# A change to a kernel

A Trainium2 kernel in raw Bass. Each change is traced through the code before it is run; then its result is given, and at the end why.

## The inputs

From the reference program:

~~~python
D_MODEL = 1024
BATCH = 1
SEQ = 512
DEPTH = 2
N_MIXERS = 2
SB_HEADS = 16
SB_HEAD_DIM = D_MODEL // SB_HEADS
Q_BLOCK = 128
HG_EXPAND = 128
HG_HEADS = D_MODEL // HG_EXPAND
HG_KEY_DIM = HG_EXPAND
HG_VAL_DIM = D_MODEL // HG_HEADS
HG_CHUNK = 64
D_FF = 4 * D_MODEL
N_SB = (DEPTH + N_MIXERS - 1) // N_MIXERS
N_HG = DEPTH // N_MIXERS
EPS = 1e-6
CHUNK = 64
CONV_K = 4
GLA_HEADS = 4
GLA_DK = 64
GLA_DV = 128
GLA_QK = GLA_HEADS * GLA_DK
GLA_WIDTH = GLA_HEADS * GLA_DV
GLA_GATE_RANK = 16
GLA_GATE_TEMP = 16.0
DIFF_HEADS = 4
DIFF_DH = 64
DIFF_DV = 2 * DIFF_DH
DIFF_QK = DIFF_HEADS * 2 * DIFF_DH
DIFF_WIDTH = DIFF_HEADS * DIFF_DV
MIX_WIDTH = GLA_WIDTH + DIFF_WIDTH
GLA_CONV_WIDTH = 2 * GLA_QK + GLA_WIDTH
SPLIT_SIZES = (GLA_QK, GLA_QK, GLA_WIDTH, GLA_GATE_RANK, GLA_WIDTH,
               DIFF_QK, DIFF_QK, DIFF_WIDTH, DIFF_WIDTH)
IN_WIDTH = 2 * GLA_QK + 2 * GLA_WIDTH + GLA_GATE_RANK + 2 * DIFF_QK + 2 * DIFF_WIDTH
_drawn_inputs = setup_inputs
def setup_inputs(seed=0):
    out = dict(first_inputs(seed))
    for name, value in second_inputs(seed + 1).items():
        if name != "x":
            out[name + "_2"] = value
    return out
def setup_inputs(seed=0):
    import zlib
    import numpy as np
    out = dict(_drawn_inputs(seed))
    spreads = {}
    factors = {'norm_gains': 2.988,
     'sb_q_gain': 8.0,
     'sb_k_gain': 8.0,
     'hg_norm_gain': 8.0,
     'b_ada_2': 3.701,
     'norm_g_2': 8.0,
     'w_gk_2': 3.286,
     'b_gk_2': 8.0,
     'gla_norm_g_2': 8.0,
     'qn_g_2': 8.0,
     'kn_g_2': 8.0,
     'lam_q1_2': 8.0,
     'lam_k1_2': 8.0,
     'lam_q2_2': 6.952,
     'lam_k2_2': 8.0,
     'diff_norm_g_2': 8.0}
    for name, (base, spread) in spreads.items():
        noise = np.random.default_rng([zlib.crc32(name.encode()), seed]).standard_normal(out[name].shape)
        drawn = base * np.exp(spread * noise) if base else spread * noise
        out[name] = __import__('jax').numpy.asarray(drawn.astype(out[name].dtype))
    for name, factor in factors.items():
        out[name] = (out[name] * factor).astype(out[name].dtype)
    return out
~~~

## The kernel

This version passes the check below. Parts that the changes do not touch are left out, as marked.

~~~python
import math
from contextlib import ExitStack
import numpy as np
import concourse.bass as bass
from concourse import mybir
P = 128
SEQ = 512
D_MODEL = 1024
KT = D_MODEL // P
ST = SEQ // P
D_FF = 4 * D_MODEL
FH = D_FF // 2 // P
# ... lines 13 to 16 left out
DH = 64
# ... lines 18 to 51 left out
M_ONES, M_HEADS, M_ID, M_KEEP = range(4)
N_MATS = M_KEEP + ST
LEVELS = [64, 32, 16, 8, 4, 2, 1]
NL = len(LEVELS) + 1
def vector_columns():
    at, n = {}, 0
    for name, width in [("ng00", KT), ("ng01", KT), ("ng10", KT), ("ng11", KT), ("qg", 1), ("kg", 1), ("hgg", 1),
                        ("c", KT)]:
        at[name] = n
        n += width
    for l in range(2):
        for name, width in [("norm_g", KT), ("b_ada", MOD_TILES), ("conv", 4 * KT), ("b_gk", 2), ("gla_g", 1),
                            ("qn", 1), ("kn", 1), ("diff_g", 1), ("lam", 4)]:
            at[f"{name}{l}"] = n
            n += width
    return at, n
VC, NVEC = vector_columns()
class At:
    def __init__(self, rep, j=None, body=0):
        if isinstance(j, int):
            rep, j = rep + j * body, None
        self.rep, self.j, self.body = rep, j, body
    def __add__(self, k):
        return At(self.rep + k, self.j, self.body)
    def of(self, mul, add=0):
        v = self.rep * mul + add
        return v if self.j is None else self.j * (self.body * mul) + v
# ... lines 79 to 81 left out
    def map(self, mul, add=0):
        return At(self.rep * mul + add, self.j, self.body * mul)
def build_program(nc, stream, ada_w, x_in, vecs_in, mats_in, lvmask_in, wgk_in, y_out):
    with ExitStack() as ctx:
        def sb(name, shape, dt):
            return ctx.enter_context(nc.sbuf_tensor(name, shape, dt))
        def psum(name, shape):
            return ctx.enter_context(nc.psum_tensor(name, shape, F32))
        def sem(name):
            return ctx.enter_context(nc.semaphore(name))
        x = sb("x", [P, KT, SEQ], F32)
        h_hi = sb("h_hi", [P, KT, SEQ], F32R)
        h_lo = sb("h_lo", [P, KT, SEQ], F32R)
        raw = sb("raw", [P, RAW, KT, P], F32)
        w_hi = sb("w_hi", [P, 2, KT, P], F32R)
        w_lo = sb("w_lo", [P, 2, KT, P], F32R)
        a_hi0 = sb("a_hi0", [P, KT, SEQ], F32R)
        a_lo0 = sb("a_lo0", [P, KT, SEQ], F32R)
        vecs = sb("vecs", [P, NVEC], F32)
        mats = sb("mats", [P, N_MATS, P], F32)
        lvmask = sb("lvmask", [P, NL, P], I32)
        mod = sb("mod", [P, 2, MOD_TILES], F32)
# ... lines 104 to 109 stand in the diff
            pass
        scr2 = sb("scr2", [P, 16, SEQ], F32)
        def a_hi(k):
            return a_hi0[:, k] if k < KT else a_hi1[:, k - KT]
        def a_lo(k):
            return a_lo0[:, k] if k < KT else a_lo1[:, k - KT]
        ps_g = [psum(f"ps_g{i}", [P, SEQ]) for i in range(2)]
        ps_zt = ctx.enter_context(nc.psum_tensor("ps_zt", [P, 4, SEQ], F32))
        ps_z, ps_t = [ps_zt[:, i] for i in range(3)], ps_zt[:, 3]
        ps_o = psum("ps_o", [P, SEQ])
        ps_s = psum("ps_s", [P, SEQ])
        vecs_in_sem, mats_in_sem, late_in = sem("vecs_in_sem"), sem("mats_in_sem"), sem("late_in")
        x_in_sem = [sem(f"x_in{k}") for k in range(KT)]
        raw_in = [sem(f"raw_in{i}") for i in range(RAW)]
        whi_ready = sem("whi_ready")
        wlo_ready = sem("wlo_ready")
        tile_used = sem("tile_used")
        x_ready = sem("x_ready")
        xsq_ready = sem("xsq_ready")
        acc_ready = sem("acc_ready")
        acc_zero = sem("acc_zero")
        nstat_ready = sem("nstat_ready")
        nln_done = sem("nln_done")
        nrstd_ready = sem("nrstd_ready")
        h_tmp = sem("h_tmp")
# ... lines 135 to 141 stand in the diff
        def ev(name):
            if name not in s:
                s[name] = sem(name)
            return s[name]
        def vec(name, k=0):
            return vecs[:, VC[name] + k:VC[name] + k + 1]
        def raw_slot(t):
            return t.rep % (RAW - 1) if t.rep < T_ATT_O else (t.rep - T_ATT_O) % RAW
        def raw_count(t):
            if t.rep < T_ATT_O:
                ring, before, n = RAW - 1, 0, t.rep
            else:
                ring, n = RAW, t.rep - T_ATT_O
                before = T_ATT_O // (RAW - 1) if raw_slot(t) < RAW - 1 else 0
            v = 16 * (before + n // ring + 1)
            return v if t.j is None else t.j * (16 * (t.body // ring)) + v
        def split_hi(act, t):
            act.wait_ge(raw_in[raw_slot(t)], raw_count(t))
            if t.rep >= 2:
                act.wait_ge(tile_used, t.of(1, -1))
            nc.scalar.activation(w_hi[:, t.rep % 2], raw[:, raw_slot(t)], ACT.Copy).then_inc(whi_ready, 1)
        def split_lo(pool, t):
            pool.wait_ge(whi_ready, t.of(1, 1))
            pool.wait_ge(wlo_ready, t.v)
            for i in range(0, KT, 2):
                ks = slice(i, i + 2)
                ins = nc.gpsimd.tensor_tensor(w_lo[:, t.rep % 2, ks], raw[:, raw_slot(t), ks],
                                              w_hi[:, t.rep % 2, ks].bitcast(F32), ALU.subtract)
            ins.then_inc(wlo_ready, 1)
        def split_lo_dve(dve, t):
            dve.wait_ge(whi_ready, t.of(1, 1))
            dve.wait_ge(wlo_ready, t.v)
            nc.vector.tensor_tensor(w_lo[:, t.rep % 2], raw[:, raw_slot(t)], w_hi[:, t.rep % 2].bitcast(F32),
                                    ALU.subtract).then_inc(wlo_ready, 1)
        def gemm(pe, t, o, rhs, kts, first, last, waits=None, free=None):
# ... lines 177 to 180 left out
            for n, (k, kk) in enumerate(kts):
                if waits is not None:
                    waits(pe, k, 0)
                nc.tensor.matmul(bank[:], w_hi[:, t.rep % 2, kk], rhs(k)[0], start=(first and n == 0), stop=False)
            for k, kk in kts:
                if waits is not None:
# ... lines 187 to 195 left out
            return h_hi[:, k], h_lo[:, k]
        def a_rhs(k):
            return a_hi(k), a_lo(k)
        ALL = [(k, k) for k in range(KT)]
        H1, H2 = ALL[:KT // 2], ALL[KT // 2:]
        def absolute(dst, src):
            return nc.vector.tensor_scalar(dst.bitcast(I32), src.bitcast(I32), 0x7FFFFFFF, None, ALU.bitwise_and)
        def early_hi(act, n, k, gain):
            act.activation(h_hi[:, k], x[:, k], ACT.Copy, scale=gain(k)).then_inc(hhi_ready, 1)
        def early_lo(dve, n, k, gain):
            dve.wait_ge(hhi_ready, KT * n + k + 1)
            nc.vector.scalar_tensor_tensor(h_lo[:, k], x[:, k], gain(k), h_hi[:, k].bitcast(F32), ALU.mult,
                                           ALU.subtract).then_inc(h_ready, 1)
        def rstd_act(act, n, power=-0.5):
            act.wait_ge(nstat_ready, n + 1)
            act.activation(rstd_x, ps_s[:], ACT.Ln, bias=small[:, 0:1], scale=1.0 / D_MODEL).then_inc(nln_done, 1)
            act.wait_ge(nln_done, n + 1)
            act.activation(rstd_x, rstd_x, ACT.Exp, scale=power).then_inc(nrstd_ready, 1)
        def clear_acc(dve, n):
            dve.wait_ge(nstat_ready, n + 1)
            nc.vector.memset(acc[:], 0.0).then_inc(acc_zero, 1)
            dve.wait_ge(acc_zero, n + 2)
        rstd_x = scr[:, 16]
# ... lines 219 to 224 stand in the diff
            nc.tensor.matmul(ps_s[:], mats[:, M_ONES], acc[:], start=True, stop=True).then_inc(nstat_ready, 1)
        def norm_act(act, n, shift):
            rstd_act(act, n)
            for k in range(KT):
                act.wait_ge(h_tmp, KT * (n - 4) + k + 1)
                act.activation(h_hi[:, k], tmp_x[k % 2], ACT.Identity, bias=shift(k)).then_inc(hhi_ready, 1)
        def norm_dve(dve, n, gain, shift, tiles_before):
            dve.wait_ge(nrstd_ready, n + 1)
            nc.vector.memset(acc[:], 0.0).then_inc(acc_zero, 1)
            dve.wait_ge(tile_used, tiles_before)
            for k in range(KT):
                if k >= 2:
                    lo_part(dve, n, k - 2, shift)
                dve.wait_ge(h_ready, KT * n + max(k - 1, 0))
                nc.vector.scalar_tensor_tensor(tmp_x[k % 2], x[:, k], gain(k), rstd_x, ALU.mult,
                                               ALU.mult).then_inc(h_tmp, 1)
            lo_part(dve, n, KT - 2, shift)
            lo_part(dve, n, KT - 1, shift)
            dve.wait_ge(acc_zero, n + 2)
        def lo_part(dve, n, k, shift):
            dve.wait_ge(hhi_ready, KT * n + k + 1)
            hi = h_hi[:, k].bitcast(F32)
            nc.vector.scalar_tensor_tensor(h_lo[:, k], tmp_x[k % 2], shift(k), hi, ALU.add,
                                           ALU.subtract).then_inc(h_ready, 1)
# ... lines 249 to 251 left out
        def resid_dve(dve, t, d, r, q, gate=None, squares=True, down=False, nxt=None):
# ... lines 253 to 259 left out
            elif gate is None:
# ... lines 261 to 271 left out
        def square_act(act, d, r, q, nxt=None):
# ... lines 273 to 277 left out
            act.activation(xsq[q.rep % 2], x[:, d.v], ACT.Square).then_inc(xsq_ready, 1)
        def prologue_act(act):
            c3 = small[:, 16:24]
            act.wait_ge(matr_ready, 3)
# ... lines 282 to 285 left out
            act.activation(c3, small[:, 24:32], ACT.Exp).then_inc(csil_act, 1)
        def blocks(ap, n):
            return ap.rearrange("p (b n) -> p b n", n=n)
        class Unit:
            def __init__(self, name, mat, width, sq, rstd):
                self.mat, self.width, self.sq, self.rstd = mat, width, sq, rstd
                self.sq_ready, self.stat_ready = sem(name + "_sq_ready"), sem(name + "_stat_ready")
                self.ln_done, self.rstd_ready = sem(name + "_ln_done"), sem(name + "_rstd_ready")
            def act_square(self, act, n, src):
                if n.rep:
                    act.wait_ge(self.stat_ready, n.v)
                act.activation(self.sq, src, ACT.Square).then_inc(self.sq_ready, 1)
            def pe_stat(self, pe, n):
                pe.wait_ge(self.sq_ready, n.of(1, 1))
                if n.rep:
                    pe.wait_ge(self.ln_done, n.v)
                nc.tensor.matmul(ps_s[:], mats[:, self.mat], self.sq, start=True,
                                 stop=True).then_inc(self.stat_ready, 1)
            def act_rstd(self, act, n, used, k):
                act.wait_ge(self.stat_ready, n.of(1, 1))
                if n.rep:
                    act.wait_ge(used, k)
                act.activation(self.rstd, ps_s[:], ACT.Ln, bias=small[:, 0:1],
# ... lines 309 to 314 stand in the diff
                self.src_ready, self.turned, self.done = (sem(name + "_src_ready"), sem(name + "_turned"),
                                                          sem(name + "_done"))
            def pe(self, pe, n, src, ready=None, free=None):
                pe.wait_ge(*(ready or (self.src_ready, n.of(1, 1))))
                if n.rep:
                    pe.wait_ge(self.done, n.v)
                if free:
                    pe.wait_ge(*free)
                for i in range(ST):
                    ins = nc.tensor.transpose(self.bank[:, i * P:(i + 1) * P], src[:, i * P:(i + 1) * P],
                                              mats[:, M_ID])
                ins.then_inc(self.turned, 1)
            def dve(self, dve, n, dst):
                dve.wait_ge(self.turned, n.of(1, 1))
                nc.vector.tensor_copy(dst, self.bank[:]).then_inc(self.done, 1)
        class LogSig:
            def __init__(self, name, buf):
                self.buf = buf
                self.abs_ready, self.exp_done = sem(name + "_abs_ready"), sem(name + "_exp_done")
                self.ln_ready, self.ready = sem(name + "_ln_ready"), sem(name + "_ready")
            def dve_abs(self, dve, n, src):
                if n.rep:
                    dve.wait_ge(self.ready, n.v)
                absolute(self.buf, src).then_inc(self.abs_ready, 1)
# ... lines 339 to 343 left out
            def dve_min(self, dve, n, src, dst):
                dve.wait_ge(self.ln_ready, n.of(1, 1))
                return nc.vector.scalar_tensor_tensor(dst, src, 0.0, self.buf, ALU.min,
                                                      ALU.subtract).then_inc(self.ready, 1)
# ... lines 348 to 354 left out
        att_unit = Unit("att", M_HEADS, DH, sq_b, rstd_b)
# ... lines 356 to 364 left out
        def att_z(pe, a, j):
# ... lines 366 to 371 left out
            for h in range(2):
                rows = slice(DH * h, DH * h + DH)
# ... lines 374 to 376 left out
        def att_wt(pe, a, j):
            pe.wait_ge(wexp_ready, unit(a, j, 1))
            for h in range(2):
                for i in range(j + 1):
                    ins = nc.tensor.transpose(z_bank[Z_SIDE[j]][:, h, P * i:P * i + P], e_b[j][:, h, P * i:P * i + P],
                                              mats[:, M_ID])
            ins.then_inc(wt_turned, 1)
        def att_pv(pe, b):
# ... lines 385 to 387 left out
            for i in range(ST):
                for h in range(2):
                    ins = nc.tensor.matmul(ps_o[DH * h:DH * h + DH, P * i:SEQ],
                                           vtok[b.rep % 2][:, P * i + DH * h:P * i + DH * h + DH],
# ... lines 392 to 394 left out
        def att_pe(pe, g, a, b):
# ... lines 396 to 411 left out
            if waits:
                norm_pe(pe, 0)
                nc.tensor.matmul(ps_t[:, 0:4], mats[:, M_ONES], sml[:, 52:56], start=True, stop=True
# ... lines 415 to 418 left out
            if g: att_unit.pe_stat(pe, g.map(2))
# ... lines 420 to 426 left out
            if g: att_unit.pe_stat(pe, g.map(2, 1))
# ... lines 428 to 455 left out
        def att_act(act, g, a, b):
# ... lines 457 to 467 left out
            if g:
# ... lines 469 to 473 left out
                att_unit.act_square(act, g.map(2), qn[g.rep % 2])
# ... lines 475 to 478 left out
            if g:
                act.wait_ge(au_ready, t.of(1, 2))
                att_unit.act_square(act, g.map(2, 1), kn[g.rep % 2])
# ... lines 482 to 490 left out
        def att_unit_dve(dve, a, j):
# ... lines 492 to 497 left out
            keep = mats[:, M_KEEP:M_KEEP + ST].rearrange("p i t -> p (i t)")[:, SEQ - w:SEQ]
# ... lines 499 to 502 left out
            nc.vector.tensor_tensor(e[:, :, 0:w], z, e[:, :, 0:w], ALU.subtract).then_inc(arg_ready, 1)
# ... lines 504 to 508 left out
        def att_olo_dve(dve, b):
            dve.wait_ge(ohi_ready, b.of(1, 1))
            nc.vector.tensor_tensor(a_lo0[:, b.v], ps_o[:], a_hi0[:, b.v].bitcast(F32),
                                    ALU.subtract).then_inc(olo_ready, 1)
# ... lines 513 to 587 left out
        ada_in = [sem(f"ada_in{i}") for i in range(ADA)]
# ... lines 589 to 610 left out
        def modulation_dve(dve, i):
            slot = i.rep % ADA
            dve.wait_ge(ada_in[slot], (i.rep // ADA + 1) * 16 if i.j is None else i.j * 16 + (i.rep // ADA * 16 + 16))
# ... lines 614 to 620 left out
        def modulation_pe(pe, i, col):
            pe.wait_ge(ada_part, i.of(1, 1))
            nc.tensor.matmul(ps_t[:, bass.ds(col.v, 1)], ada_sum[:, i.rep % ADA], mats[:, M_ONES, 0:1], start=True,
# ... lines 624 to 650 left out
        def ffn_act(act, m, T, n, R, Q, nxt=None):
            for half in range(2):
                for quarter in (2 * half, 2 * half + 1):
                    dst = a_hi0 if quarter % 2 == 0 else a_hi1
                    for j in quarter_loop(act, m, quarter):
                        for k in range(4):
# ... lines 657 to 671 left out
                            act.activation(dst[:, At(k, j, 4).v], r_b[k % 2], ACT.Square).then_inc(ahi_ready, 1)
# ... lines 673 to 695 left out
        def ffn_dve(dve, m, T, n, R, Q, nxt=None):
            dve.wait_ge(nrstd_ready, n + 1)
            clear_acc(dve, n)
            for half in range(2):
                for quarter in (2 * half, 2 * half + 1):
                    hi, lo = (a_hi0, a_lo0) if quarter % 2 == 0 else (a_hi1, a_lo1)
                    for j in quarter_loop(dve, m, quarter):
                        for k in range(4):
# ... lines 704 to 713 left out
                            nc.vector.tensor_tensor(lo[:, at], s_b[k % 2], hi[:, at].bitcast(F32),
                                                    ALU.subtract).then_inc(a_ready, 1)
# ... lines 716 to 735 left out
        h_ls, h_turn, h_unit = LogSig("h_ls", ls_b), Turn("h_v", ps_t), Unit("h_unit", M_ONES, P, hsq_b, hrstd_b)
# ... lines 737 to 745 left out
        ORDER_HG = [NL - 1] + list(range(NL - 1))
# ... lines 747 to 800 left out
        def hg_pe(pe, g, a, b):
# ... lines 802 to 814 left out
            if b: h_unit.pe_stat(pe, b)
# ... lines 816 to 868 left out
        def hg_act(act, g, a, b):
# ... lines 870 to 875 left out
            if b:
                act.wait_ge(hpv_ready, b.of(1, 1))
                act.wait_ge(holo_ready, b.v)
                h_unit.act_square(act, b, ps_o[:])
# ... lines 880 to 904 left out
        def hg_front_dve(dve, g, part, stage=0):
# ... lines 906 to 928 left out
            if part == 0:
# ... lines 930 to 934 left out
                nc.vector.tensor_tensor(kf_b, lf_b, bank, ALU.subtract).then_inc(hkf_ready, 1)
# ... lines 936 to 938 left out
                for i in range(ST):
                    ts = slice(P * i, P * i + P)
                    nc.vector.tensor_tensor_scan(bb[par][:, ts], mats[:, M_ONES], lf_b[:, ts], 0.0, ALU.mult,
# ... lines 942 to 944 left out
                nc.vector.tensor_tensor(cc[par], bb[par], kf_b, ALU.subtract).then_inc(hc_ready, 1)
# ... lines 946 to 979 left out
        def hg_sel_dve(dve, a, n):
# ... lines 981 to 986 left out
            dst, src, mask = blocks(sd_b, P), blocks(ps_z[n % 3][:], P), lvmask[:, ORDER_HG[n]]
            shape = [P, ST, P]
            if n:
                w = LEVELS[ORDER_HG[n]]
                dst, src = (v.rearrange("p i (b n) -> p i b n", n=2 * w)[:, :, :, w:2 * w] for v in (dst, src))
                mask, shape = blocks(mask, 2 * w)[:, :, w:2 * w], [P, ST, P // (2 * w), w]
            nc.vector.copy_predicated(dst, mask.unsqueeze(1).to_broadcast(shape), src).then_inc(hsel_done, 1)
        def hg_dve(dve, g, a, b):
# ... lines 995 to 1019 left out
            if b:
                dve.wait_ge(hohi_ready, b.of(1, 1))
                nc.vector.tensor_tensor(a_lo0[:, b.v], ot_b, a_hi0[:, b.v].bitcast(F32),
                                        ALU.subtract).then_inc(holo_ready, 1)
# ... lines 1024 to 1043 left out
        def hg_d_pool(pool, a, l):
# ... lines 1045 to 1047 left out
            if l == 7:
                n = SEQ // P - 1
                nc.gpsimd.tensor_tensor(blocks(d[:, 0:n * P], P), blocks(c[:, 0:n * P], P),
                                        b[:, P - 1:n * P:P].unsqueeze(2).to_broadcast([P, n, P]),
                                        ALU.subtract).then_inc(hdk_ready, 1)
# ... lines 1053 to 1056 left out
            nc.gpsimd.tensor_tensor(d[:, :, w:2 * w], b[:, :, w:2 * w], ref, ALU.subtract).then_inc(hd_ready, 1)
            nc.gpsimd.tensor_tensor(d[:, :, 0:w], c[:, :, 0:w], ref, ALU.subtract).then_inc(hdk_ready, 1)
# ... lines 1059 to 1061 left out
        ITEMS = [("gla", p) for p in range(GLA_PAIRS)] + [("diff", h) for h in range(DIFF_HEADS)]
        FIRST_TILE = {it: 1 + 6 * it[1] if it[0] == "gla" else 1 + 6 * GLA_PAIRS + 4 * it[1] for it in ITEMS}
        OWN = {"gla": {}, "diff": {1: [("evac", 0)], 2: [("stat", "q")], 3: [("evac", 1)], 4: [("stat", "k")],
                                   5: [("evac", 2)], 6: [("turn", "v")], 7: [("evac", 3)],
                                   8: [("ln", 3), ("evac2", 3), ("exp", 3)], 9: [("evac3", 3)]}}
        for _c in range(4):
            OWN["gla"].setdefault(2 * _c + 1, []).extend([("taps", _c), ("evac", _c)])
# ... lines 1069 to 1071 left out
        for _i in (1, 3, 5, 7, 9):
            OWN["gla"][_i].sort(key=lambda s: ("taps", "evac2", "evac").index(s[0]))
        for _c in range(4, 6):
            OWN["gla"].setdefault(2 * _c + 1, []).append(("evac", _c))
            OWN["gla"].setdefault(2 * _c + 2, []).extend([("ln", _c), ("evac2", _c), ("exp", _c)])
            OWN["gla"].setdefault(2 * _c + (3 if _c == 4 else 2), []).insert(0 if _c == 4 else 3, ("evac3", _c))
        BACK = {("gla", "gla"): {0: [("decay",)], 1: [("decay2",)], 2: [("turn", 0)], 4: [("turn", 1)],
                                 6: [("turn", "k")], 8: [("update",)], 10: [("read",), ("square", 0)],
                                 11: [("stat", 0), ("square", 1)], 12: [("olo", 0)], 13: [("stat", 1)],
                                 14: [("olo", 1)]},
                ("gla", "diff"): {0: [("decay",)], 1: [("decay2",), ("turn", 0)], 2: [("turn", 1)],
                                  3: [("turn", "k")], 4: [("update",)], 6: [("read",), ("square", 0)],
                                  7: [("stat", 0), ("square", 1)], 8: [("olo", 0)], 9: [("stat", 1)],
                                  10: [("olo", 1)]},
                ("diff", "diff"): {0: [("scores", 0)], 1: [("scores", 1)], 2: [("attn", 0), ("scores", 2)],
                                   4: [("attn", 1), ("scores", 3)], 5: [("attn", 2)], 7: [("attn", 3)],
                                   8: [("pv",), ("square", "o")], 9: [("stat", "o")], 10: [("olo", "o")]}}
        DRAIN = [[(0, 0, 3)], [(1, 0, 3)], [(0, 3, 5)], [(1, 3, 4)], [(1, 4, 5)], [(0, 5, 6)], [],
                 [], [(1, 5, 6), (0, 6, 7)], [(1, 6, 7)]]
        def schedule():
# ... lines 1092 to 1094 left out
            for it in ITEMS + [None]:
                n = 0 if it is None else (12 if it[0] == "gla" else 8)
# ... lines 1097 to 1103 left out
                if before:
                    back = BACK[before[0], it[0] if it else "diff"]
# ... lines 1106 to 1111 left out
                if it is None:
# ... lines 1113 to 1116 left out
                            steps += [("out",) + d for d in DRAIN[i]]
                before = it
            return steps
        STEPS = schedule()
        STATS = [s[1:] for s in STEPS if s[0] == "stat"]
        TURNS = [s[1:] for s in STEPS if s[0] == "turn"]
        SWISH = [s[1:] for s in STEPS if s[0] == "evac3"]
        SILUS = [s if s[0] == "gate" else s[1:] for s in STEPS if s[0] == "gate" or s[1:] in SWISH and s[0] == "evac"]
        def nth(order, key, l):
            return At(l * len(order) + order.index(key))
        def swish_n(c, it, l):
            return l * len(SWISH) + SWISH.index((c, it)) + 1
        def item_n(it, l, per=1):
            return (l * (GLA_PAIRS if it[0] == "gla" else DIFF_HEADS) + it[1]) * per
        def parity(it):
            return ITEMS.index(it) % 2
        res = [[scr[:, 6 * i + k] for k in range(6)] for i in range(2)]
        cv_b, bls_b, gx_b, glr_b = [scr[:, 12], scr[:, 13]], scr[:, 14], scr[:, 15], scr[:, 16]
        gb_b = [scr2[:, 0], scr2[:, 1]]
        bsq_b, brstd_b, bot_b, bvT_b = (scr2[:, 2 + i] for i in range(4))
        dec_b, ktok_b, vtok_b = scr2[:, 6], scr2[:, 7], [scr2[:, 8], scr2[:, 9]]
        st_b = scr2[:, 10:12].rearrange("p a s -> p (a s)")
# ... lines 1139 to 1145 stand in the diff
        glr_ready, gate_ready, gx_ready, gb_ready = ev("glr_ready"), ev("gate_ready"), ev("gx_ready"), ev("gb_ready")
        gdec_ready, gdec_exp, gdec_end, gk_ready = ev("gdec_ready"), ev("gdec_exp"), ev("gdec_end"), ev("gk_ready")
        gu_ready, gs_ready, go_ready = ev("gu_ready"), ev("gs_ready"), ev("go_ready")
        ds_ready, dmask_ready, dmax_ready, dneg_ready, dexp_ready = (ev("ds_ready"), ev("dmask_ready"),
                                                                     ev("dmax_ready"), ev("dneg_ready"), ev("dexp_ready"))
        drec_ready, dscale_ready, dp_ready, dattn_ready, dturned, dat_ready, dpv_ready = (
            ev("drec_ready"), ev("dscale_ready"), ev("dp_ready"), ev("dattn_ready"), ev("dturned"), ev("dat_ready"),
            ev("dpv_ready"))
        bog_ready, bohi_ready, bolo_ready = ev("bog_ready"), ev("bohi_ready"), ev("bolo_ready")
        N_BACK = 2 * GLA_PAIRS + DIFF_HEADS
        def out_n(it, m, l):
            return l * N_BACK + (2 * it[1] + m if it[0] == "gla" else 2 * GLA_PAIRS + it[1])
        def reader(tile, l):
            if tile == 0:
                return glr_ready, l + 1
            if tile < FIRST_TILE["diff", 0]:
                p, c = divmod(tile - 1, 6)
                if c < 4:
                    return cv_done, (l * GLA_PAIRS + p) * 12 + 3 * c + 3
                return bres_ready, swish_n(c, ("gla", p), l)
            h, c = divmod(tile - FIRST_TILE["diff", 0], 4)
            if c < 2:
                return bstd_used, nth(STATS, ("qk"[c], ("diff", h)), l).v + 1
            if c == 2:
                return dv_ready, item_n(("diff", h), l) + 1
            return bres_ready, swish_n(c, ("diff", h), l)
        def stat_src(name, it, l):
            t = T_B2 + l * B2_TILES + FIRST_TILE[it]
            if name in ("q", "k"):
                return ps_g[(t + "qk".index(name)) % 2], M_HEADS, DH
            return (ps_z[2] if name == 1 else ps_o), M_ONES, P
        def conv_tile(c, it):
            return {0: it[1], 1: 2 + it[1], 2: 4 + 2 * it[1], 3: 5 + 2 * it[1]}[c]
        def silu_src(c, it, l):
            return cv_b[c % 2] if it[0] == "gla" and c < 4 else ps_g[(T_B2 + l * B2_TILES + FIRST_TILE[it] + c) % 2][:]
        def b2_pe(pe, l):
            T = T_B2 + l * B2_TILES
            for s in STEPS:
                it = s[-1]
                if s[0] == "gemm":
                    tile, half = s[1], s[2]
                    gemm(pe, At(T + tile), T + tile, h_rhs, H2 if half else H1, not half, bool(half),
                         h_waits(4 + l) if tile == 0 else None,
                         reader(tile - 2, l) if tile >= 2 and not half else None)
                elif s[0] == "gate":
                    p = s[1]
                    pe.wait_ge(glr_ready, l + 1)
                    pe.wait_ge(late_in, 32)
                    nc.tensor.matmul(ps_z[p][:], wgk[:, l, P * p:P * p + P], glr_b[0:GATE_RANK], start=True,
                                     stop=True).then_inc(gate_ready, 1)
                elif s[0] == "out":
                    d, k0, k1 = s[1:]
                    tile = B2_TILES - KT + d
                    gemm(pe, At(T + tile), T + tile, a_rhs, ALL[k0:k1], k0 == 0, False,
# ... lines 1200 to 1210 stand in the diff
                    if s[1] == "k":
                        pe.wait_ge(gk_ready, item_n(it, l) + 1)
                    elif s[1] in (0, 1):
                        pe.wait_ge(bres_ready, swish_n(2 + s[1], it, l))
                    else:
                        pe.wait_ge(dv_ready, item_n(it, l) + 1)
                    if n.v:
                        pe.wait_ge(b_turn.done, n.v)
                    for i in range(ST):
                        ts = slice(P * i, P * i + P)
                        ins = nc.tensor.transpose(ps_t[:, ts], src[:, ts], mats[:, M_ID])
                    ins.then_inc(b_turn.turned, 1)
                elif s[0] == "update":
                    pe.wait_ge(b_turn.done, nth(TURNS, ("k", it), l).v + 1)
                    for c in range(NCH):
                        r = slice(CHUNK * (c % 2), CHUNK * (c % 2) + CHUNK)
                        for m in range(2):
                            ins = nc.tensor.matmul(
                                ps_z[c % 2][DH * m:DH * m + DH, P * (c // 2):P * (c // 2) + P],
                                ktok_b[r, P * (c // 2) + DH * m:P * (c // 2) + DH * m + DH],
                                vtok_b[m][r, P * (c // 2):P * (c // 2) + P], start=True, stop=True,
                                skip_group_check=True)
                    ins.then_inc(gu_ready, 1)
                elif s[0] == "read":
# ... lines 1235 to 1238 left out
                    for c in range(NCH):
                        cs = slice(CHUNK * c, CHUNK * c + CHUNK)
                        for m in range(2):
                            r = slice(DH * m, DH * m + DH)
# ... lines 1243 to 1246 left out
                elif s[0] == "scores":
                    j, w = s[1], P * (s[1] + 1)
                    pe.wait_ge(bstd_used, nth(STATS, ("k", it), l).v + 1)
                    pe.wait_ge(dexp_ready, (item_n(it, l) * ST + j) * 2)
                    for m in range(2):
                        r = slice(DH * m, DH * m + DH)
                        nc.tensor.matmul(ps_z[m][:, 0:w], res[parity(it)][0][r, P * j:P * j + P],
                                         res[parity(it)][1][r, 0:w], start=True, stop=True).then_inc(ds_ready, 1)
                elif s[0] == "attn":
# ... lines 1256 to 1258 left out
                    for i in range(j + 1):
                        ts = slice(P * i, P * i + P)
                        ins = nc.tensor.transpose(ps_z[2][:, ts], p_b[j % 2][0][:, ts], mats[:, M_ID])
# ... lines 1262 to 1269 left out
        def b2_act(act, l):
            T = T_B2 + l * B2_TILES
            for s in STEPS:
# ... lines 1273 to 1280 left out
                elif s[0] == "gate":
# ... lines 1282 to 1285 left out
                    b_ls.act(act, nth(SILUS, s, l))
# ... lines 1287 to 1293 left out
                elif s[0] == "ln":
                    b_ls.act(act, nth(SILUS, s[1:], l))
                elif s[0] == "exp":
                    act.wait_ge(b_ls.ready, nth(SILUS, s[1:], l).v + 1)
                    dst = res[parity(it)][s[1]]
                    act.activation(dst, dst, ACT.Exp).then_inc(bexp_ready, 1)
                elif s[0] == "evac" and it[0] == "diff" and s[1] < 3:
# ... lines 1301 to 1303 left out
                    if s[1] < 2:
                        b_unit.act_square(act, nth(STATS, ("qk"[s[1]], it), l), bank)
                    else:
                        n = nth(TURNS, ("v", it), l)
# ... lines 1308 to 1310 left out
                elif s[0] == "square":
                    n = nth(STATS, s[1:], l)
                    src, mat, width = stat_src(s[1], it, l)
                    if s[1] in (0, 1):
                        act.wait_ge(go_ready, item_n(it, l, 2) + s[1] + 1)
                        b_unit.act_square(act, n, src[:])
                    elif s[1] == "o":
                        act.wait_ge(dpv_ready, item_n(it, l) + 1)
                        b_unit.act_square(act, n, src[:])
                elif s[0] == "stat":
                    n = nth(STATS, s[1:], l)
                    b_unit.width = stat_src(s[1], it, l)[2]
                    b_unit.act_rstd(act, n, bstd_used, n.v)
# ... lines 1324 to 1344 left out
        def b2_silu_dve(dve, l, c, it, src):
            dve.wait_ge(bexp_ready, swish_n(c, it, l))
            dst = res[parity(it)][c]
            scale = float(DH) ** -0.5 if it[0] == "gla" and c == 0 else 1.0
            nc.vector.scalar_tensor_tensor(dst, dst, scale, src, ALU.mult, ALU.mult).then_inc(bres_ready, 1)
        def b2_dve(dve, l):
            T = T_B2 + l * B2_TILES
            for s in STEPS:
                it = s[-1]
                if s[0] == "gate":
                    p, n = s[1], nth(SILUS, s, l)
                    dve.wait_ge(gx_ready, l * 2 + p + 1)
                    b_ls.dve_abs(dve, n, gx_b)
                elif s[0] == "gate2":
                    p, n = s[1], nth(SILUS, ("gate", s[1]), l)
                    b_ls.dve_min(dve, n, gx_b, gx_b)
                    dve.wait_ge(b_ls.ready, n.v + 1)
                    for c in range(NCH):
                        cs = slice(CHUNK * c, CHUNK * c + CHUNK)
                        nc.vector.tensor_tensor_scan(gb_b[p][:, cs], mats[:, M_ONES, 0:CHUNK], gx_b[:, cs], 0.0,
                                                     ALU.mult, ALU.add).then_inc(gb_ready, 1)
                elif s[0] == "taps":
                    c, bank = s[1], ps_g[(T + FIRST_TILE[it] + s[1]) % 2]
                    src = silu_src(c, it, l)
                    dve.wait_ge(cv_first, (l * GLA_PAIRS + it[1]) * 4 + c + 1)
                    done = (l * GLA_PAIRS + it[1]) * 12 + 3 * c
                    for tap in range(1, 4):
                        if tap > 1:
                            dve.wait_ge(cv_done, done + tap - 1)
# ... lines 1374 to 1379 stand in the diff
                    if it[0] == "gla" and c < 4:
                        dve.wait_ge(cv_done, (l * GLA_PAIRS + it[1]) * 12 + 3 * c + 3)
                    b_ls.dve_abs(dve, nth(SILUS, (c, it), l), silu_src(c, it, l))
                elif s[0] == "evac2":
# ... lines 1384 to 1389 stand in the diff
                    dve.wait_ge(b_unit.rstd_ready, n + 1)
                    if s[1] in ("q", "k"):
                        gain = vec(f"qn{l}") if s[1] == "q" else small[:, 3 + l:4 + l]
                        nc.vector.scalar_tensor_tensor(res[parity(it)]["qk".index(s[1])], src[:], gain, brstd_b,
                                                       ALU.mult, ALU.mult).then_inc(bstd_used, 1)
                        continue
                    m = s[1] if it[0] == "gla" else 0
                    k = out_n(it, m, l)
                    gain = vec(f"gla_g{l}") if it[0] == "gla" else small[:, 5 + l:6 + l]
                    dve.wait_ge(bolo_ready, k)
                    nc.vector.scalar_tensor_tensor(bot_b, src[:], gain, brstd_b, ALU.mult,
                                                   ALU.mult).then_inc(bstd_used, 1)
                    dve.wait_ge(bstd_used, n + 1)
                    z = res[parity(it)][4 + m] if it[0] == "gla" else res[parity(it)][3]
                    nc.vector.tensor_tensor(bot_b, bot_b, z, ALU.mult).then_inc(bog_ready, 1)
                elif s[0] == "olo":
                    k = out_n(it, s[1] if it[0] == "gla" else 0, l)
                    dve.wait_ge(bohi_ready, k + 1)
                    nc.vector.tensor_tensor(a_lo0[:, k % N_BACK], bot_b, a_hi0[:, k % N_BACK].bitcast(F32),
                                            ALU.subtract).then_inc(bolo_ready, 1)
                elif s[0] == "turn":
                    dst = {"k": ktok_b, 0: vtok_b[0], 1: vtok_b[1], "v": res[parity(it)][2]}[s[1]]
                    b_turn.dve(dve, nth(TURNS, s[1:], l), dst)
# ... lines 1413 to 1462 left out
        def b2_pool(pool, l):
            T = T_B2 + l * B2_TILES
            for s in STEPS:
# ... lines 1466 to 1469 left out
                elif s[0] == "decay":
# ... lines 1471 to 1474 left out
                    nc.gpsimd.tensor_tensor(blocks(dec_b, CHUNK), g,
                                            g[:, :, CHUNK - 1:CHUNK].to_broadcast([P, NCH, CHUNK]),
                                            ALU.subtract).then_inc(gdec_ready, 1)
# ... lines 1478 to 1481 left out
        def _(sp):
# ... lines 1483 to 1488 left out
            sp.dma_start(mats[:], mats_in.rearrange("p (m f) -> p m f", f=P)).then_inc(mats_in_sem, 16)
# ... lines 1490 to 1523 left out
        def _(act):
# ... lines 1525 to 1527 left out
            for k in range(KT):
# ... lines 1529 to 1532 left out
                act.activation(xsq[k % 2], x[:, k], ACT.Square).then_inc(xsq_ready, 1)
# ... lines 1534 to 1540 left out
                split_hi(act, At(T_B2 + l * B2_TILES + 1))
                norm_act(act, 4 + l, lambda k: mod[:, l, k:k + 1])
                b2_act(act, l)
                out_act(act, T_B2 + l * B2_TILES + B2_TILES - KT, (6 + l) * KT, (5 + l) * KT, l == 0, l == 1)
        @block.vector
        def _(dve):
            nc.vector.memset(acc[:], 0.0).then_inc(acc_zero, 1)
            nc.vector.memset(small[:, 0:1], EPS).then_inc(matr_ready, 1)
            dve.wait_ge(vecs_in_sem, 16)
            nc.vector.tensor_scalar(small[:, 1:2], vec("kg"), float(DH) ** -0.5, None, ALU.mult).then_inc(matr_ready, 1)
            c = vecs[:, VC["c"]:VC["c"] + KT]
            absolute(small[:, 16:24], c).then_inc(matr_ready, 1)
            for l in range(2):
                lam0 = LAM_INIT[l]
                nc.vector.tensor_scalar(small[:, 3 + l:4 + l], vec(f"kn{l}"), float(DH) ** -0.5, None, ALU.mult)
                nc.vector.tensor_scalar(small[:, 5 + l:6 + l], vec(f"diff_g{l}"), 1.0 - lam0, None, ALU.mult)
                q, k = (vecs[:, VC[f"lam{l}"] + i:VC[f"lam{l}"] + 4:2] for i in range(2))
                nc.vector.tensor_tensor(sml[:, 52 + 2 * l:54 + 2 * l], q, k, ALU.mult).then_inc(matr_ready, 1)
            dve.wait_ge(csil_act, 2)
            nc.vector.scalar_tensor_tensor(small[:, 24:32], c, 0.0, small[:, 16:24], ALU.min,
                                           ALU.subtract).then_inc(csil_dve, 1)
            dve.wait_ge(acc_zero, 1)
            for k in range(KT):
# ... lines 1564 to 1569 stand in the diff
            dve.wait_ge(csil_act, 4)
            for l in range(2):
                nc.vector.tensor_scalar(sml[:, 60:61], sml[:, 56 + 2 * l:57 + 2 * l], LAM_INIT[l], None,
                                        ALU.add).then_inc(lam_ready, 1)
                dve.wait_ge(lam_ready, 2 * l + 1)
                nc.vector.tensor_tensor(sml[:, 48 + l:49 + l], sml[:, 57 + 2 * l:58 + 2 * l], sml[:, 60:61],
                                        ALU.subtract).then_inc(lam_ready, 1)
                dve.wait_ge(lam_ready, 2 * l + 2)
            pipelined(dve, att_dve, PAIRS)
            out_dve(dve, T_ATT_O, 0, KT, nxt=(1, GAIN[1]))
            ffn_dve(dve, 0, T_MLP0, 1, KT, 2 * KT, (2, GAIN[2]))
            clear_acc(dve, 2)
            dve.wait_ge(late_in, 32)
            nc.vector.memset(scr2[:, 4:9], 0.0).then_inc(hzero, 1)
            dve.wait_ge(hzero, 1)
            pipelined(dve, hg_dve, HG_HEADS)
            out_dve(dve, T_HG_O, 3 * KT, 3 * KT, nxt=(3, GAIN[3]), low=True)
            ffn_dve(dve, 1, T_MLP1, 3, 4 * KT, 4 * KT)
            for l in range(2):
                norm_dve(dve, 4 + l, lambda k: mod[:, l, KT + k:KT + k + 1], lambda k: mod[:, l, k:k + 1],
                         T_B2 + l * B2_TILES)
                b2_dve(dve, l)
                out_dve(dve, T_B2 + l * B2_TILES + B2_TILES - KT, (6 + l) * KT, (5 + l) * KT,
                        lambda d: mod[:, l, bass.ds(d.of(1, 2 * KT), 1)], l == 0)
# ... lines 1594 to 1604 left out
def lay_out(np, a):
# ... lines 1606 to 1642 left out
    mats = np.stack([r == r + 0 * c, r // DH == c // DH, r == c] + keep,
# ... lines 1644 to 1648 left out
    parts = [stream, ada, a["x"][0].T.reshape(KT, P, SEQ), vecs, mats, lvmask, wgk]
# ... lines 1650 to 1665 left out
~~~

## The check

Each version is built for the chip and then run in the instruction-level simulator with its race detector on. The run must end, and the outputs must be finite and agree with the reference within bounds. A version can fail by a data race, a semaphore race, a deadlock, NaN or inf, wrong values, a read of memory that it has not written, or a refusal by the build. The simulator fills memory that was never written with NaN and refuses most reads of bytes that still belong to an earlier tile.

## Change 1, to the kernel above

~~~diff
--- before.py
+++ after.py
@@ -104,6 +104,7 @@
         small = sb("small", [P, 32], F32)
         sml = sb("sml", [P, 64], F32)
         acc = sb("acc", [P, SEQ], F32)
+        rmats = sb("rmats", [P, 2, P], F32R)
         wgk = sb("wgk", [GATE_RANK, 2, 2 * P], F32)
         scr = sb("scr", [P, 17, SEQ], F32)
         with nc.sbuf_tensor("a_hi1", [P, KT, SEQ], F32R) as a_hi1, nc.sbuf_tensor("a_lo1", [P, KT, SEQ], F32R) as a_lo1:
@@ -135,7 +136,7 @@
         scaled = sem("scaled")
         hhi_ready = sem("hhi_ready")
         h_ready = sem("h_ready")
-        matr_ready = sem("matr_ready")
+        matr_ready, rmats_ready = sem("matr_ready"), sem("rmats_ready")
         y_done = sem("y_done")
         csil_act, csil_dve, lam_dot, lam_ready = sem("csil_act"), sem("csil_dve"), sem("lam_dot"), sem("lam_ready")
         s = {}
@@ -219,6 +220,7 @@
         tmp_x = [scr[:, 14], scr[:, 15]]
         def norm_pe(pe, n):
             pe.wait_ge(mats_in_sem, 16)
+            pe.wait_ge(rmats_ready, 1)
             pe.wait_ge(acc_ready, KT * (n + 1))
             if n:
                 pe.wait_ge(nln_done, n)
@@ -309,6 +311,24 @@
                                scale=1.0 / self.width).then_inc(self.ln_done, 1)
                 act.wait_ge(self.ln_done, n.of(1, 1))
                 act.activation(self.rstd, self.rstd, ACT.Exp, scale=-0.5).then_inc(self.rstd_ready, 1)
+        class SplitUnit(Unit):
+            def __init__(self, name, mat, width, sq, rstd, hi, lo):
+                super().__init__(name, mat, width, sq, rstd)
+                self.hi, self.lo, self.lo_ready = hi, lo, sem(name + "_lo_ready")
+            def act_square(self, act, n, src):
+                super().act_square(act, n, src)
+                act.activation(self.hi, src, ACT.Square).then_inc(self.sq_ready, 1)
+            def dve_low(self, dve, n):
+                dve.wait_ge(self.sq_ready, n.of(2, 2))
+                nc.vector.tensor_tensor(self.lo, self.sq, self.hi.bitcast(F32), ALU.subtract).then_inc(self.lo_ready, 1)
+            def pe_stat(self, pe, n, mat=None):
+                ones = rmats[:, self.mat if mat is None else mat]
+                pe.wait_ge(self.sq_ready, n.of(2, 2))
+                if n.rep:
+                    pe.wait_ge(self.ln_done, n.v)
+                nc.tensor.matmul(ps_s[:], ones, self.hi, start=True, stop=False)
+                pe.wait_ge(self.lo_ready, n.of(1, 1))
+                nc.tensor.matmul(ps_s[:], ones, self.lo, start=False, stop=True).then_inc(self.stat_ready, 1)
         class Turn:
             def __init__(self, name, bank):
                 self.bank = bank
@@ -1139,7 +1159,8 @@
         at_b = scr2[:, 6:10]
         p_b = [[scr2[:, 10 + 2 * j + m] for m in range(2)] for j in range(2)]
         b_ls, b_turn = LogSig("b_ls", bls_b), Turn("b_turn", ps_t)
-        b_unit = Unit("b_unit", M_HEADS, DH, bsq_b, brstd_b)
+        b_unit = SplitUnit("b_unit", M_HEADS, DH, bsq_b, brstd_b, a_lo1[:, KT - 2],
+                           a_lo1[:, KT - 1])
         cv_first = ev("cv_first")
         bstd_used, bexp_ready, bres_ready, cv_done, dv_ready = (ev("bstd_used"), ev("bexp_ready"), ev("bres_ready"),
                                                                 ev("cv_done"), ev("dv_ready"))
@@ -1200,11 +1221,7 @@
                          lambda e, k, term: e.wait_ge(bolo_ready, l * N_BACK + k + 1), reader(tile - 2, l) if k0 == 0 else None)
                 elif s[0] == "stat":
                     n = nth(STATS, s[1:], l)
-                    pe.wait_ge(b_unit.sq_ready, n.v + 1)
-                    if n.v:
-                        pe.wait_ge(b_unit.ln_done, n.v)
-                    nc.tensor.matmul(ps_s[:], mats[:, stat_src(s[1], it, l)[1]], bsq_b, start=True,
-                                     stop=True).then_inc(b_unit.stat_ready, 1)
+                    b_unit.pe_stat(pe, n, stat_src(s[1], it, l)[1])
                 elif s[0] == "turn":
                     src = {"k": res[parity(it)][1], 0: res[parity(it)][2], 1: res[parity(it)][3], "v": bvT_b}[s[1]]
                     n = nth(TURNS, s[1:], l)
@@ -1374,6 +1391,8 @@
                         nc.vector.scalar_tensor_tensor(src[:, tap:SEQ], bank[:, 0:SEQ - tap],
                                                        vec(f"conv{l}", (3 - tap) * KT + conv_tile(c, it)),
                                                        src[:, tap:SEQ], ALU.mult, ALU.add).then_inc(cv_done, 1)
+                elif s[0] == "evac" and it[0] == "diff" and s[1] < 2:
+                    b_unit.dve_low(dve, nth(STATS, ("qk"[s[1]], it), l))
                 elif s[0] == "evac" and (it[0] == "gla" or s[1] == 3):
                     c = s[1]
                     dve.wait_ge(tile_used, T + FIRST_TILE[it] + c + 1)
@@ -1384,6 +1403,8 @@
                     b_ls.dve_min(dve, nth(SILUS, s[1:], l), silu_src(s[1], it, l), res[parity(it)][s[1]])
                 elif s[0] == "evac3":
                     b2_silu_dve(dve, l, s[1], it, silu_src(s[1], it, l))
+                elif s[0] == "square":
+                    b_unit.dve_low(dve, nth(STATS, s[1:], l))
                 elif s[0] == "stat":
                     n = nth(STATS, s[1:], l).v
                     src = stat_src(s[1], it, l)[0]
@@ -1564,6 +1585,7 @@
                 early_lo(dve, 0, k, GAIN[0])
                 sum_dve(dve, At(k))
             dve.wait_ge(mats_in_sem, 16)
+            nc.vector.tensor_copy(rmats[:], mats[:, M_ONES:M_HEADS + 1]).then_inc(rmats_ready, 1)
             clear_acc(dve, 0)
             dve.wait_ge(csil_act, 3)
             nc.vector.tensor_tensor(csil, c, small[:, 16:24], ALU.mult).then_inc(csil_dve, 1)
~~~

### Trace

1. The hunks, in order.
- `rmats` is added: [P, 2, P] F32R, 2·128·4 = 1024 bytes per partition, allocated before `wgk`, `scr`, `a_hi1`, `a_lo1` and `scr2`.
- One semaphore, `rmats_ready`, is added.
- `norm_pe` gains `pe.wait_ge(rmats_ready, 1)`.
- `SplitUnit(Unit)` is added: two squares per use, `dve_low`, and a two-matmul `pe_stat` into `ps_s`; new semaphore `lo_ready`.
- `b_unit` becomes a `SplitUnit` with hi = `a_lo1[:, 6]` and lo = `a_lo1[:, 7]`.
- The PE "stat" step calls `b_unit.pe_stat`.
- DVE gains `dve_low` at diff "evac" 0/1 and at "square".
- DVE gains the `tensor_copy` into `rmats`.

2. Space. The growth is 1 KiB. `RAW` and the `MOD_TILES` constant are left out, so the total cannot be formed. The hi and lo tiles add no allocation.

3. `rmats`. Source `mats[:, M_ONES:M_HEADS + 1]` is `mats[:, 0:2]`, shape [P, 2, P], matching the destination. The copy follows `dve.wait_ge(mats_in_sem, 16)`, so the bytes are loaded. It is SBUF to SBUF on VectorE, with a rounding write to F32R of 0/1 values, which is exact. `M_ONES` = 0 and `M_HEADS` = 1 index it correctly, and `mat is None` does not confuse 0 with absence.

4. Can the new `norm_pe` wait hang? `norm_pe(pe, 0)` already waits `acc_ready, KT * 1`, which comes from the DVE loop of `sum_dve`. The copy stands after that loop and before `clear_acc(dve, 0)`, which is the first of these that needs `nstat_ready`. Thus the copy needs nothing from `norm_pe`. Later calls meet value 1 already. The PE reads `rmats` only in the b2 phase, after `norm_pe` in its own queue, so one wait covers every read.

5. Where do hi and lo lie? `a_hi1` and `a_lo1` leave their `with` at `pass`, and `scr2` is allocated next. Each a-tile is 8·512·4 = 16 KiB and `scr2` is 16·2 KiB = 32 KiB, so on stack reuse `a_lo1[:, 6]` at 16+12 = 28 KiB is `scr2[:, 14]`, and `a_lo1[:, 7]` is `scr2[:, 15]`. Does any b2 buffer use these? Printed: `gb_b` 0–1; `bsq_b` to `bvT_b` 2–5; `dec_b` 6; `ktok_b` 7; `vtok_b` 8–9; `st_b` 10–11; `at_b` 6–9; `p_b` 10, 11, 12, 13. The definitions run without a gap into the hunk, and slots 14 and 15 are absent. The "out" steps use `a_rhs` with k < 8, hence `a_hi0`/`a_lo0`, since `N_BACK` is 2·2+4 = 8 (two pairs). No overlap is seen.

6. Are the earlier users of those bytes finished? MLP1 reads `a_lo1` on PE for its last quarter. `norm_dve` waits `tile_used` ≥ `T_B2` before writing `tmp_x`, and `norm_act` follows through `h_tmp`. So ACT reaches b2 after those matmuls, and DVE likewise. Any earlier HG use lies before MLP1. The phase change is ordered.

7. Counts. STATS holds 2 pairs × 2 + 4 heads × 3 = 16 entries per layer.
- n = 0: ACT writes `bsq_b`, then hi, and `sq_ready` reaches 2. DVE waits 2 and `lo_ready` becomes 1. PE waits 2, then 1, and `stat_ready` becomes 1 from the second matmul only.
- n = 7: ACT waits `stat_ready` ≥ 7; `sq_ready` reaches 16; `n.of(2, 2)` = 16; `lo_ready` 8.
- n = 31 (layer 1, last): wait 64, and 32 uses × 2 = 64.
`act_rstd` still waits `stat_ready` n+1, and the parent's `act_square` still waits n. The counts agree.

8. Reuse hazards. Could ACT overwrite `bsq_b` while DVE still subtracts? ACT's use n waits `stat_ready` ≥ n, incremented by the lo matmul, which waited `lo_ready`, incremented by that subtraction. Could ACT overwrite hi early? The lo matmul follows the hi matmul, and the Trainium skill's TensorE page states that matmuls start and complete in program order. Could DVE overwrite lo early? Its `sq_ready` wait of 2n+2 is reached only by a square behind `stat_ready` ≥ n. The second square has no wait of its own, but it sits behind the first on the same queue and touches a different destination. All three close.

9. The PSUM sources. ACT now reads the bank twice. For diff q, the next writer of that bank waits `reader`, namely `bstd_used` for that stat, which follows `rstd_ready`, `stat_ready` and both squares. For `ps_z[2]` and `ps_o`, DVE's own read at "stat" is also behind both squares, so a gate built on that read covers them. The remaining gates of "read" and "pv" are in lines left out.

10. The `ps_s` group. First matmul `start=True, stop=False`, then `start=False, stop=True`, over the same 128×512 fp32, one bank. PE only waits between them, so no other group opens. By the skill's PSUM page the second adds where the first set its bits. ACT reads after `stat_ready`, and PE waits `ln_done` ≥ n before overwriting.

11. Deadlock: is every `dve_low` ahead of its stat, and each stat ahead of the next square?
- Gla behind gla: square 0 at slot 10, stat 0 then square 1 at 11, stat 1 at 13.
- Gla behind diff: evac 0 at 1, stat q at 2, evac 1 at 3, stat k at 4, square 0 at 6, stat 0 and square 1 at 7, stat 1 at 9.
- Diff behind diff: evac 0 at 1, stat q at 2, evac 1 at 3, stat k at 4, square o at 8, stat o at 9.
In slots 7 and 11 the stat is listed first. The sequence alternates strictly, so no square waits for a stat later in the schedule.

12. Does DVE's new block starve PE? At diff evac 0 DVE waits ACT's square, and ACT needs the tile's gemm. For diff head h ≥ 1, tile c = 0, that gemm's `reader` is `dv_ready` of the previous head, produced at that head's slot 6. Tile c = 2 waits `bstd_used` from stat q at slot 2, before its gemm at slot 4. At "square" ACT waits `go_ready` or `dpv_ready` from the "read" or "pv" step listed ahead of it. PE's `scores` waits concern earlier steps (`dexp_ready` for j earlier matrices). Every printed dependency points backward in STEPS. The middle of b2_act and the tail of b2_dve are left out.

13. Branch dispatch. The new diff evac branch takes s[1] = 0 or 1; the next branch still takes gla and s[1] == 3. `"qk"[s[1]]` with `it` gives the key `("q", it)`, which equals `s[1:]` of its stat step. "square" keys are `(0, it)`, `(1, it)`, `("o", it)`, all in STATS. Every stat kind has one `dve_low`.

14. Operand legality and values. The matmul has F32R on both sides, like `gemm` with `w_hi` and `h_hi`; moving width 512. hi is written by an activation into F32R, lo by a subtract into F32R, both rounding writes. The subtract has two SBUF inputs starting at partition 0. hi + lo recovers the square to well beyond one F32R rounding, and the ones are exact, so the sums keep close to the former accuracy.

15. Weighing. The riskiest access is ACT's write into `a_lo1[:, 6]`, which shares bytes with `scr2[:, 14]`; it closes on the buffer list ending at `p_b` slot 13 and on `dve.wait_ge(tile_used, tiles_before)`. The next is the blocking `dve_low`, closed by the square-before-stat order of BACK and OWN. No fault stands, so the forecast is a pass, with the left-out lines as the remaining doubt.

Verdict before the run: it passes the check (chance of passing: 87 in 100).

### Result

The version passed the check. It also gave the right result on a Trainium2 chip.

## Why change 1 passed

A near version deadlocked:

~~~text
DeadlockException: Deadlock detected!
simulate(): machine quiescent with 16 timeline(s) still parked — deadlock:
  core 0 I-11934: parked on SemWait { wait: SyncWait { sync_type: semaphore, id: 122, ant_name: Some("nstat_ready"), wait_mode: sem_ge_imm, wait_value: Some(1), wait_reg: None }, receive_overhead_ns: 7 }
  core 0 I-16201: parked on SemWait { wait: SyncWait { sync_type: semaphore, id: 115, ant_name: Some("whi_ready"), wait_mode: sem_ge_imm, wait_value: Some(3), wait_reg: None }, receive_overhead_ns: 8 }
[cut]
~~~

From that version to this one:

~~~diff
--- before.py
+++ after.py
@@ -1586,6 +1586,6 @@
                 sum_dve(dve, At(k))
             dve.wait_ge(mats_in_sem, 16)
+            nc.vector.tensor_copy(rmats[:], mats[:, M_ONES:M_HEADS + 1]).then_inc(rmats_ready, 1)
             clear_acc(dve, 0)
-            nc.vector.tensor_copy(rmats[:], mats[:, M_ONES:M_HEADS + 1]).then_inc(rmats_ready, 1)
             dve.wait_ge(csil_act, 3)
             nc.vector.tensor_tensor(csil, c, small[:, 16:24], ALU.mult).then_inc(csil_dve, 1)
~~~

The easiest place to break is the start-up handshake. PE gains `pe.wait_ge(rmats_ready, 1)` in `norm_pe`, ahead of the matmul that increments `nstat_ready`. DVE's `clear_acc(dve, 0)` waits `nstat_ready` ≥ 1. So the copy that increments `rmats_ready` must precede `clear_acc(dve, 0)` in DVE's program. It does: it follows `dve.wait_ge(mats_in_sem, 16)` and the `sum_dve` loop, and neither needs `nstat_ready`.

The near version had the two lines swapped. DVE stopped in `clear_acc`, PE stopped on `rmats_ready`, and neither could release the other. The message fits: I-11934 is parked on `nstat_ready` ≥ 1. That is likely DVE's `clear_acc`, though `rstd_act` waits for the same value, and PE's own line lies in the cut part. The wait of I-16201 on `whi_ready` ≥ 3 is likely a consequence: the third `split_hi` waits `tile_used` ≥ 1 from PE, and ACT may also have stopped ahead of it in `rstd_act`; the lines that would tell which are left out.

The rule comes from the code: an engine runs its waits in program order, so an increment must stand ahead of any wait that depends on it. The rest holds by counts: two `sq_ready` and one `lo_ready` per stat, with ACT's next square behind `stat_ready`.

The trace in hindsight. The forecast was right, and step 4 decided it: it places the copy ahead of `clear_acc(dve, 0)`, "the first of these that needs `nstat_ready`", exactly the order the near version reversed.

Step 12 has one false detail: `dv_ready`, "produced at that head's slot 6". The PE step `("turn", "v")` stands at slot 6 and itself waits `dv_ready`, so the increment must come earlier, most likely at `("evac", 2)` in slot 5; the incrementing line is left out. The conclusion is unaffected.

The recount of step 7 stands: 16 stats per layer, 32 uses, a last wait of 64. Steps 9 and 12 rested partly on left-out lines, and step 2 could form no total; the pass settles these for the simulator, and the reported chip run gave the right result.

To carry over. When a change adds a wait to one engine's start-up path, find the increment that meets it and check that no wait ahead of that increment on its own engine depends on what the newly waiting engine does next.
